# Attention loop on one core: interleaving of the next group's query projection with the compressed-score unit on PE, and placement of the modulation-accumulator clears on DVE

A Trainium2 kernel in raw Bass, reviewed for correctness before it was run.

## The reference

~~~python
import jax, jax.numpy as jnp
from jax import lax
import numpy as np
D_MODEL = 1024
BATCH = 1
SEQ = 512
DEPTH = 2
N_A_LAYERS = DEPTH // 2
N_B_LAYERS = DEPTH - N_A_LAYERS
CONV_WIDTH = 3
N_HEADS = 16
HEAD_DIM = D_MODEL // N_HEADS
N_KV_HEADS = 4
GQA_GROUP = N_HEADS // N_KV_HEADS
CMP_BLOCK = 32
CMP_STRIDE = 16
CMP_HIDDEN = 4 * HEAD_DIM
SEL_BLOCK = 64
SEL_TOP = 16
WINDOW = 512
Q_BLOCK = 128
N_EXPERTS = 16
N_GROUPS = 4
EXPERTS_PER_GROUP = N_EXPERTS // N_GROUPS
TOP_K = 2
D_FF_EXPERT = D_MODEL // 2
ALPHA = (2 * DEPTH) ** 0.25
BETA = (8 * DEPTH) ** -0.25
LN_EPS = 1e-5
NEG = -1e30
FORCE = 1e9
kernel_name = "hybrid_shortconv_nsa_yoco_moe"
def layer_norm(x, g, b):
    xf = x.astype(jnp.float32)
    mu = jnp.mean(xf, -1, keepdims=True)
    var = jnp.mean(jnp.square(xf - mu), -1, keepdims=True)
    y = (xf - mu) * lax.rsqrt(var + LN_EPS)
    return (y * g.astype(jnp.float32) + b.astype(jnp.float32)).astype(x.dtype)
def masked_softmax(s, mask, axis):
    s = jnp.where(mask, s, NEG)
    m = jnp.max(s, axis=axis, keepdims=True)
    e = jnp.where(mask, jnp.exp(s - m), 0.0)
    return e / jnp.maximum(jnp.sum(e, axis=axis, keepdims=True), 1e-30)
def short_conv_mixer(u, w_in, conv_w, conv_b, w_out):
    bch = u @ w_in
    b_gate, c_gate, h = jnp.split(bch, 3, axis=-1)
    z = c_gate * h
    z = lax.conv_general_dilated(
        z, conv_w[:, None, :], window_strides=(1,),
        padding=[(CONV_WIDTH - 1, 0)],
        dimension_numbers=("NWC", "WIO", "NWC"),
        feature_group_count=D_MODEL) + conv_b
    return (b_gate * z) @ w_out
def nsa_shared_kv(s, w_kv, cmp_pe, cmp_w1, cmp_b1, cmp_w2, cmp_b2):
    B, S, _ = s.shape
    kv = (s @ w_kv).reshape(B, S, 6, N_KV_HEADS, HEAD_DIM)
    kv = jnp.transpose(kv, (2, 0, 3, 1, 4))
    k_c, v_c, k_s, v_s, k_w, v_w = kv[0], kv[1], kv[2], kv[3], kv[4], kv[5]
    n_cmp = (S - CMP_BLOCK) // CMP_STRIDE + 1
    idx = jnp.arange(n_cmp)[:, None] * CMP_STRIDE + jnp.arange(CMP_BLOCK)[None, :]
    def compress(t, i):
        blocks = t[:, :, idx] + cmp_pe[i]
        flat = blocks.reshape(B, N_KV_HEADS, n_cmp, CMP_BLOCK * HEAD_DIM)
        hdn = jax.nn.gelu(flat @ cmp_w1[i] + cmp_b1[i])
        return hdn @ cmp_w2[i] + cmp_b2[i]
    kc = compress(k_c, 0)
    vc = compress(v_c, 1)
    n_sel = S // SEL_BLOCK
    ks = k_s.reshape(B, N_KV_HEADS, n_sel, SEL_BLOCK, HEAD_DIM)
    vs = v_s.reshape(B, N_KV_HEADS, n_sel, SEL_BLOCK, HEAD_DIM)
    pad = ((0, 0), (0, 0), (WINDOW, 0), (0, 0))
    kw = jnp.pad(k_w, pad)
    vw = jnp.pad(v_w, pad)
    return kc, vc, ks, vs, kw, vw
def nsa_mixer(u, w_qg, b_g, w_o, kc, vc, ks, vs, kw, vw):
    B, S, _ = u.shape
    f32 = jnp.float32
    qg = u @ w_qg
    q = qg[..., :N_HEADS * HEAD_DIM].reshape(B, S, N_KV_HEADS, GQA_GROUP, HEAD_DIM)
    q = jnp.transpose(q, (0, 2, 3, 1, 4)) * (HEAD_DIM ** -0.5)
    g = jax.nn.sigmoid((qg[..., N_HEADS * HEAD_DIM:] + b_g).astype(f32))
    g = jnp.transpose(g.reshape(B, S, N_KV_HEADS, GQA_GROUP, 3), (0, 2, 3, 1, 4))
    n_cmp = kc.shape[2]
    n_sel = ks.shape[2]
    cmp_start = jnp.arange(n_cmp) * CMP_STRIDE
    cmp_end = cmp_start + CMP_BLOCK - 1
    sel_start = jnp.arange(n_sel) * SEL_BLOCK
    overlap = jnp.clip(
        jnp.minimum(cmp_start[:, None] + CMP_BLOCK, sel_start[None, :] + SEL_BLOCK)
        - jnp.maximum(cmp_start[:, None], sel_start[None, :]), 0, None).astype(f32) / CMP_BLOCK
    n_top = min(SEL_TOP, n_sel)
    bi = jnp.arange(B)[:, None, None, None]
    hi = jnp.arange(N_KV_HEADS)[None, :, None, None]
    jsel = jnp.arange(n_sel)
    def block(i):
        s0 = i * Q_BLOCK
        qb = lax.dynamic_slice_in_dim(q, s0, Q_BLOCK, axis=3)
        gb = lax.dynamic_slice_in_dim(g, s0, Q_BLOCK, axis=3)
        t = s0 + jnp.arange(Q_BLOCK)
        sc = jnp.einsum("bhgqd,bhnd->bhgqn", qb, kc).astype(f32)
        pc = masked_softmax(sc, cmp_end[None, :] <= t[:, None], -1)
        o_c = jnp.einsum("bhgqn,bhnd->bhgqd", pc.astype(vc.dtype), vc)
        imp = jnp.einsum("bhgqn,nj->bhqj", pc, overlap)
        cur = t // SEL_BLOCK
        allowed = jsel[None, :] <= cur[:, None]
        forced = (jsel[None, :] == 0) | (jsel[None, :] == cur[:, None]) | (jsel[None, :] == cur[:, None] - 1)
        score = jnp.where(forced & allowed, FORCE, jnp.where(allowed, imp, NEG))
        top_val, top_idx = lax.top_k(score, n_top)
        sel_ok = top_val > 0.5 * NEG
        kg = ks[bi, hi, top_idx]
        vg = vs[bi, hi, top_idx]
        kpos = top_idx[..., None] * SEL_BLOCK + jnp.arange(SEL_BLOCK)
        ms = sel_ok[..., None] & (kpos <= t[None, None, :, None, None])
        ssel = jnp.einsum("bhgqd,bhqnkd->bhgqnk", qb, kg).astype(f32)
        ps = masked_softmax(ssel, ms[:, :, None], (-2, -1))
        o_s = jnp.einsum("bhgqnk,bhqnkd->bhgqd", ps.astype(vg.dtype), vg)
        kwb = lax.dynamic_slice_in_dim(kw, s0, WINDOW + Q_BLOCK, axis=2)
        vwb = lax.dynamic_slice_in_dim(vw, s0, WINDOW + Q_BLOCK, axis=2)
        wpos = s0 - WINDOW + jnp.arange(WINDOW + Q_BLOCK)
        mw = (wpos[None, :] <= t[:, None]) & (wpos[None, :] > t[:, None] - WINDOW) & (wpos[None, :] >= 0)
        sw = jnp.einsum("bhgqd,bhkd->bhgqk", qb, kwb).astype(f32)
        pw = masked_softmax(sw, mw, -1)
        o_w = jnp.einsum("bhgqk,bhkd->bhgqd", pw.astype(vwb.dtype), vwb)
        o = gb[..., 0:1] * o_c + gb[..., 1:2] * o_s + gb[..., 2:3] * o_w
        return o.astype(u.dtype)
    o = lax.map(block, jnp.arange(S // Q_BLOCK))
    o = jnp.transpose(o, (1, 0, 4, 2, 3, 5)).reshape(B, S, N_HEADS * HEAD_DIM)
    return o @ w_o
def grouped_moe(u, router_w, router_bias, w_gu, w_down):
    B, S, D = u.shape
    f32 = jnp.float32
    tok = u.reshape(-1, D)
    aff = jax.nn.softmax((tok @ router_w).astype(f32), axis=-1)
    biased = aff + router_bias.astype(f32)
    grp_score = lax.top_k(biased.reshape(-1, N_GROUPS, EXPERTS_PER_GROUP), TOP_K)[0].sum(-1)
    best = jnp.argmax(grp_score, axis=-1)
    in_grp = (jnp.arange(N_EXPERTS) // EXPERTS_PER_GROUP)[None, :] == best[:, None]
    _, idx = lax.top_k(jnp.where(in_grp, biased, NEG), TOP_K)
    w = jnp.take_along_axis(aff, idx, axis=-1)
    w = w / jnp.sum(w, -1, keepdims=True)
    comb = jnp.sum(jax.nn.one_hot(idx, N_EXPERTS, dtype=f32) * w[..., None], axis=-2)
    out = jnp.zeros_like(tok)
    for e in range(N_EXPERTS):
        gate, up = jnp.split(tok @ w_gu[e], 2, axis=-1)
        out = out + comb[:, e:e + 1].astype(tok.dtype) * ((jax.nn.silu(gate) * up) @ w_down[e])
    return out.reshape(B, S, D)
def setup_inputs(seed: int = 0) -> dict:
    key = jax.random.key(seed)
    ks = jax.random.split(key, 24)
    f32 = jnp.float32
    D = D_MODEL
    nrm = lambda k, shape, s: jax.random.normal(k, shape, f32) * s
    gate_pattern = jnp.repeat(jnp.array([0.0, 0.0, 1.0, 0.0, 0.0, 1.0], f32), D)
    return {
        "x": nrm(ks[0], (BATCH, SEQ, D), 1.0),
        "c": nrm(ks[1], (BATCH, D), 1.0),
        "ada_w": nrm(ks[2], (DEPTH, D, 6 * D), 0.1 * D ** -0.5),
        "ada_b": gate_pattern[None, :] + nrm(ks[3], (DEPTH, 6 * D), 0.02),
        "ln_g": 1.0 + nrm(ks[4], (DEPTH, 2, D), 0.02),
        "ln_b": nrm(ks[5], (DEPTH, 2, D), 0.02),
        "conv_w_in": nrm(ks[6], (N_A_LAYERS, D, 3 * D), D ** -0.5),
        "conv_w": nrm(ks[7], (N_A_LAYERS, CONV_WIDTH, D), CONV_WIDTH ** -0.5),
        "conv_b": nrm(ks[8], (N_A_LAYERS, D), 0.02),
        "conv_w_out": nrm(ks[9], (N_A_LAYERS, D, D), BETA * D ** -0.5),
        "w_kv": nrm(ks[10], (D, 6 * N_KV_HEADS * HEAD_DIM), D ** -0.5),
        "cmp_pe": nrm(ks[11], (2, CMP_BLOCK, HEAD_DIM), 0.02),
        "cmp_w1": nrm(ks[12], (2, CMP_BLOCK * HEAD_DIM, CMP_HIDDEN), (CMP_BLOCK * HEAD_DIM) ** -0.5),
        "cmp_b1": nrm(ks[13], (2, CMP_HIDDEN), 0.02),
        "cmp_w2": nrm(ks[14], (2, CMP_HIDDEN, HEAD_DIM), CMP_HIDDEN ** -0.5),
        "cmp_b2": nrm(ks[15], (2, HEAD_DIM), 0.02),
        "w_qg": nrm(ks[16], (N_B_LAYERS, D, N_HEADS * HEAD_DIM + 3 * N_HEADS), D ** -0.5),
        "b_g": nrm(ks[17], (N_B_LAYERS, 3 * N_HEADS), 0.02),
        "w_o": nrm(ks[18], (N_B_LAYERS, N_HEADS * HEAD_DIM, D), BETA * (N_HEADS * HEAD_DIM) ** -0.5),
        "router_w": nrm(ks[19], (D, N_EXPERTS), D ** -0.5),
        "router_bias": nrm(ks[20], (N_EXPERTS,), 0.01),
        "w_gu": nrm(ks[21], (DEPTH, N_EXPERTS, D, 2 * D_FF_EXPERT), D ** -0.5),
        "w_down": nrm(ks[22], (DEPTH, N_EXPERTS, D_FF_EXPERT, D), BETA * D_FF_EXPERT ** -0.5),
    }
def reference(x, c, ada_w, ada_b, ln_g, ln_b, conv_w_in, conv_w, conv_b, conv_w_out,
              w_kv, cmp_pe, cmp_w1, cmp_b1, cmp_w2, cmp_b2, w_qg, b_g, w_o,
              router_w, router_bias, w_gu, w_down):
    mod = jnp.einsum("bd,lde->lbe", jax.nn.silu(c), ada_w) + ada_b[:, None, :]
    shared = None
    for l in range(DEPTH):
        sh1, sc1, g1, sh2, sc2, g2 = jnp.split(mod[l][:, None, :], 6, axis=-1)
        u = x * (1.0 + sc1) + sh1
        if l < N_A_LAYERS:
            y = short_conv_mixer(u, conv_w_in[l], conv_w[l], conv_b[l], conv_w_out[l])
        else:
            if l == N_A_LAYERS:
                shared = nsa_shared_kv(x, w_kv, cmp_pe, cmp_w1, cmp_b1, cmp_w2, cmp_b2)
            lb = l - N_A_LAYERS
            y = nsa_mixer(u, w_qg[lb], b_g[lb], w_o[lb], *shared)
        x = layer_norm(ALPHA * x + g1 * y, ln_g[l, 0], ln_b[l, 0])
        u = x * (1.0 + sc2) + sh2
        y = grouped_moe(u, router_w, router_bias, w_gu[l], w_down[l])
        x = layer_norm(ALPHA * x + g2 * y, ln_g[l, 1], ln_b[l, 1])
    return x
_drawn_inputs = setup_inputs
def setup_inputs(seed=0):
    import zlib
    import numpy as np
    out = dict(_drawn_inputs(seed))
    spreads = {}
    factors = {'cmp_pe': 13.681, 'cmp_b1': 5.288, 'cmp_b2': 4.704, 'b_g': 26.675}
    for name, (base, spread) in spreads.items():
        noise = np.random.default_rng([zlib.crc32(name.encode()), seed]).standard_normal(out[name].shape)
        drawn = base * np.exp(spread * noise) if base else spread * noise
        out[name] = __import__('jax').numpy.asarray(drawn.astype(out[name].dtype))
    for name, factor in factors.items():
        out[name] = (out[name] * factor).astype(out[name].dtype)
    return out
~~~

## The kernel before

This version passed the check below.

Parts that the change does not touch are left out, as marked.

~~~python
from contextlib import ExitStack
import concourse.bass as bass
from concourse import mybir
F32 = mybir.dt.float32
F32R = mybir.dt.float32r
BF16 = mybir.dt.bfloat16
U32 = mybir.dt.uint32
ALU = mybir.AluOpType
ACT = mybir.ActivationFunctionType
AX_X = mybir.AxisListType.X
P = 128
BANK = 512
D = 1024
SEQ = 512
DEPTH = 2
KD = D // P
TT = SEQ // P
NH, HD, NKV = 16, 64, 4
GQA = NH // NKV
NCMP, CMP_STRIDE, CMP_BLOCK = 31, 16, 32
NE, NG, EPG, FF = 16, 4, 4, 512
ALPHA = (2 * DEPTH) ** 0.25
LN_EPS = 1e-5
NEG = -1e30
LEAST = 2.0 ** -125
BLK = 2048
NRAW = 6
NSPLIT = 3
NADA = 4
CAP = 128
LIMIT = CAP
EBLK = 6
SH1, SC1, G1, SH2, SC2, G2 = range(6)
C_CW, C_CB, C_B1, C_B2, C_PE, C_PES, C_AB = 0, 24, 32, 36, 45, 77, 109
def hybrid_trunk(nc, x, c, ada_w, ada_b, ln_g, ln_b, conv_w_in, conv_w, conv_b, conv_w_out,
# ... lines 36 to 43 left out
    cmp1 = [cmp_w1[i].rearrange("(k p) n -> p k n", p=P)[:, 8 * kh:8 * kh + 8, :]
            for i in range(2) for kh in range(2)]
    qw = [w_qg[0].rearrange("(k p) n -> p k n", p=P)[:, :, g * 2 * P:(g + 1) * 2 * P] for g in range(NKV)]
    ow = [cols4(w_o[0], kh, n * BANK) for n in range(2) for kh in range(2)]
    B_CONV = 0
    B_COUT = B_CONV + len(conv_in)
    B_MOE = [B_COUT + len(conv_out), 0]
    B_KV = B_MOE[0] + NE * EBLK
    B_KVG = [B_KV, B_KV + 2, B_KV + 6]
    B_CMP = [B_KV + 4, B_KV + 8]
    B_Q = B_KV + len(kv) + len(cmp1)
    B_O = B_Q + len(qw)
    B_MOE[1] = B_O + len(ow)
    B_END = B_MOE[1] + NE * EBLK
    def shape_block(ap, src):
        return ap.rearrange("p (k n) -> p k n", n=src.shape[2])
    with ExitStack() as ctx:
# ... lines 61 to 72 left out
        def sem(name):
            return ctx.enter_context(nc.semaphore(name))
# ... lines 75 to 88 left out
        KB = 1024
# ... lines 90 to 138 left out
        bank = [ctx.enter_context(nc.psum_tensor(f"bank{i}", [P, BANK], F32)) for i in range(3)]
        turned2 = ctx.enter_context(nc.psum_tensor("bank34", [P, 2 * BANK], F32))
        bank += [turned2[:, r * BANK:(r + 1) * BANK] for r in range(2)]
        bank += [ctx.enter_context(nc.psum_tensor("bank5", [P, BANK], F32))]
        turned4 = ctx.enter_context(nc.psum_tensor("bank67", [P, 2 * BANK], F32))
# ... lines 144 to 163 left out
        ROW_SLOT = {("mod", SC1): 1, ("mod", SH1): 2, ("g", 0): 1, ("b", 0): 2, ("mod", G1): 0,
                    ("mod", G2): 0}
        mod_order = [(l, v) for l in range(DEPTH) for v in (SC1, SH1, G1, SC2, SH2, G2)]
        R = {k: i for i, k in enumerate(row_plan)}
# ... lines 168 to 216 left out
        N_SMALL = 9
# ... lines 218 to 238 left out
        N_CONST = 6
        FOLD_MADE = 4
        class AdaPass:
            def __init__(self, j0, j1, ring, accs, bias, row_, n_ring, n_acc):
                self.j0, self.j1, self.ring, self.accs, self.bias, self.row = j0, j1, ring, accs, bias, row_
                self.n_ring, self.n_acc = n_ring, n_acc
                n = j1 - j0
                self.loaded = [Count(f"ada{j0}_in{i}", 16 * n * KD // n_ring) for i in range(n_ring)]
                self.cleared = Count("ada_cleared", n if bias is None else 1)
                self.bias_in, self.mac = Count(f"ada{j0}_bias_in", 16 * n), Count("ada_mac", n * KD)
                self.summed, self.row_made, self.stored = (Count("mod_sum", n), Count("mod_row", 2 * n),
                                                           Count("mod_stored", 16 * n))
# ... lines 251 to 255 left out
        PRO_BANK = ((3, 2), (7, 7))
# ... lines 257 to 331 left out
        ada_a = AdaPass(2, 8, ada, acc, bias0, modrow, NADA, 2)
        ada_b2 = AdaPass(8, 12, ada2, acc2, None, acc2, NADA, 4)
        def ada_loads(pool, s, j):
            l, v = mod_order[j]
            n = j - s.j0
            if s.bias is None:
                pool.wait_ge(*s.cleared.at(n + 1))
# ... lines 339 to 349 left out
        def mod_store(pool, s, j):
            pool.wait_ge(*s.row_made.at(2 * (j - s.j0 + 1)))
            row_ap = s.row[0:1, (j - s.j0) % s.n_acc, :] if s.bias is None else s.row[0:1, :]
            pool.dma_start(scratch["mods"][j:j + 1, :], row_ap).then_inc(s.stored.sem, 16)
        def mod_stored(pool, j):
            s = ada_a if j < ada_a.j1 else ada_b2
            pool.wait_ge(*s.stored.at(16 * (j - s.j0 + 1 if j < ada_a.j1 else 4)))
        def row_load(pool, key):
            kind, l, v = key
            if kind == "mod":
                j = mod_order.index((l, v))
                mod_stored(pool, j)
                src = scratch["mods"][j, :]
            else:
                src = (ln_g if kind == "g" else ln_b)[l, v]
            if row_count(key):
                pool.wait_ge(row_used[row_slot(key)], row_count(key))
            pool.dma_start(row(key), src.partition_broadcast(P)).then_inc(row_in[row_slot(key)], 16)
        def ada_clear(dve, s, n):
            if n >= s.n_acc:
                dve.wait_ge(*s.stored.at(16 * (n - s.n_acc + 1)))
            nc.vector.memset(s.accs[:, n % s.n_acc, :], 0.0).then_inc(s.cleared.sem, 1)
        def ada_macs(dve, s, t0, n):
            for t in range(t0, min(t0 + n, (s.j1 - s.j0) * KD)):
                j, k = t // KD, t % KD
                dve.wait_ge(*s.loaded[t % s.n_ring].at(16 * (t // s.n_ring + 1)))
                if k == 0 and s.bias is None and j + 1 < s.j1 - s.j0:
                    ada_clear(dve, s, j + 1)
                if k == 0:
                    dve.wait_ge(*s.bias_in.at(16 * (j + 1)))
                    if s.bias is not None and j >= s.n_acc:
                        dve.wait_ge(*s.summed.at(j - s.n_acc + 1))
                    if s.bias is not None and j == 0:
                        dve.wait_ge(*pro_cols.at(4))
                if t:
                    dve.wait_ge(*s.mac.at(t))
                a = s.accs[:, j % s.n_acc, :]
                nc.vector.scalar_tensor_tensor(out=a, in0=s.ring[:, t % s.n_ring, :], scalar=silu_c[:, k:k + 1],
                                               in1=a if k or s.bias is None else s.bias[:], op0=ALU.mult,
                                               op1=ALU.add).then_inc(s.mac.sem, 1)
        def mac_half_dve(dve, s, t, h):
            j, k = t // KD, t % KD
            if h == 0:
                dve.wait_ge(*s.loaded[t % s.n_ring].at(16 * (t // s.n_ring + 1)))
                if k == 0:
                    if j + 1 < s.j1 - s.j0:
                        ada_clear(dve, s, j + 1)
                    dve.wait_ge(*s.bias_in.at(16 * (j + 1)))
                if t:
                    dve.wait_ge(*s.mac.at(t))
            c_ = slice(h * BANK, (h + 1) * BANK)
            a = s.accs[:, j % s.n_acc, c_]
            m = nc.vector.scalar_tensor_tensor(out=a, in0=s.ring[:, t % s.n_ring, c_], scalar=silu_c[:, k:k + 1], in1=a,
                                               op0=ALU.mult, op1=ALU.add)
            if h == 1:
                m.then_inc(s.mac.sem, 1)
        def mod_sums(pe, s, j, banks):
            n = j - s.j0
            pe.wait_ge(*s.mac.at((n + 1) * KD))
            if n >= 1:
                pe.wait_ge(*s.row_made.at(2 * n))
            for h in range(2):
                m = nc.tensor.matmul(banks[h][0:1, :], ones_col[:, 0:1],
                                     s.accs[:, n % s.n_acc, h * BANK:(h + 1) * BANK], start=True, stop=True)
            m.then_inc(s.summed.sem, 1)
        def mod_rows(act, s, j, banks):
            n = j - s.j0
            act.wait_ge(*s.summed.at(n + 1))
            if n >= 1:
                act.wait_ge(*s.stored.at(16 * n))
            dst = s.row[0:1, n % s.n_acc, :] if s.bias is None else s.row[0:1, :]
            for h in range(2):
                nc.scalar.activation(dst[:, h * BANK:(h + 1) * BANK], banks[h][0:1, :],
                                     ACT.Copy).then_inc(s.row_made.sem, 1)
        class Turn:
            def __init__(self, ready=None, banks=(4, 5, 6, 7), split=True):
                self.banks = banks
                self.ready = ready or Count("turn_ready", TT)
                self.turned = Count("turn_turned", 2 * TT)
                self.hi, self.lo = Count("turn_hi", 2 * TT), Count("turn_lo", 2 * TT * split)
        def turn_pe_rows(pe, s, src, i):
            pe.wait_ge(*s.ready.at(i + 1))
            if i >= 2:
                pe.wait_ge(*s.lo.at(2 * i - 2))
            for k in range(KD):
                for r in range(2):
# ... lines 436 to 632 left out
        N_CIN = len(conv_in)
        MACS = (0, 0, 6, 4, 4, 4, 6, 6, 6, 4, 2, 2)
        MACS_LAST = (5, 9)
        SUM_AT = {5: 2, 7: 3, 8: 4, 10: 5}
        def conv_bank(g, m):
            return bank[4 + m if g == 1 else m]
        def conv_product(eng, g, m):
            if m < 3:
                eng.wait_ge(conv_mm, 3 * g + m + 1)
            else:
                eng.wait_ge(blk_used, conv_order.index((g, 1)) + 1)
        def conv_pe(pe):
            for b in range(N_CIN):
# ... lines 646 to 824 left out
        def front_rows_pool(pool, s):
# ... lines 826 to 828 left out
            row_load(pool, ("b", l, 0))
            mod_stored(pool, mod_order.index((l, SC2)))
            pool.dma_start(us[:, 1, :], scratch["mods"][mod_order.index((l, SC2)), :].partition_broadcast(P)
                           ).then_inc(s.pre_in.sem, 16)
        def front_pool(pool, s):
            l = s.l
            mod_stored(pool, mod_order.index((l, SH2)))
            pool.dma_start(brow[:], scratch["mods"][mod_order.index((l, SH2)), :].partition_broadcast(P)
                           ).then_inc(s.pre_in.sem, 16)
            for i, src in enumerate((scratch["mods"][mod_order.index((l, SC2)), :],
                                     scratch["mods"][mod_order.index((l, SH2)), :], ln_g[l, 0], ln_b[l, 0],
                                     ln_g[l, 1], ln_b[l, 1])):
                pool.dma_start(mod_r[KD * i:KD * (i + 1), :], src.rearrange("(k p) -> k p", p=P)).then_inc(s.pre_in.sem, 16)
# ... lines 842 to 850 left out
        POOL_ROWS = 2
# ... lines 852 to 870 left out
        PAIRS = NE // 2
# ... lines 872 to 921 left out
        IN_HALVES = ("xg_turned", "sg_made", "h_made", "h_turned", "ht_hi_made", "ht_lo_made")
# ... lines 923 to 998 left out
        def route_dve(dve, s):
            def go(ins):
                link(dve, dve_n, dve_step, ins)
            V = nc.vector
# ... lines 1003 to 1034 left out
        def picks_dve(dve, s):
            def go(ins):
                link(dve, dve_n, dve_step, ins)
            V = nc.vector
# ... lines 1039 to 1043 left out
        def counts_dve(dve, s):
            def go(ins):
                link(dve, dve_n, dve_step, ins)
            V = nc.vector
# ... lines 1048 to 1074 left out
        def pass_dve(dve, s):
            def go(ins):
                link(dve, dve_n, dve_step, ins)
            V = nc.vector
# ... lines 1079 to 1084 left out
        def far_dve(dve, s):
            def go(ins):
                link(dve, dve_n, dve_step, ins)
            V = nc.vector
# ... lines 1089 to 1242 left out
        HALF = FF // 2
# ... lines 1244 to 1446 left out
        OVER_STEPS = 6 + 2 * TT
# ... lines 1448 to 1513 left out
        def over_dve(dve, s):
# ... lines 1515 to 1517 left out
            V = nc.vector
# ... lines 1519 to 1666 left out
        END_BANKS = ((0, 1), (2, 3), (6, 7), (4, 5))
# ... lines 1668 to 1745 left out
        SEL, WIN = 0, 1
        HC = 2
        NC4 = NKV * NCMP
        VW = HD
        vsw = at("vsw", [P, 2, TT, NKV, VW], F32, S0)
        S1 = S0 + (2 * TT * NKV * VW * 4 + 31) // 32 * 32
        NF = NC4 + 1
        fl_lo = at("fl_lo", [P, 16, NF], F32R, S1 + 8 * KB)
# ... lines 1754 to 1756 left out
        craw = at("craw", [P, HC * P], F32, S1 + 7 * KB)
        q2 = at("q2", [P, 2, GQA, SEQ], F32R, S1)
        vo0 = at("vo0", [P, 2, SEQ], F32R, S1 + 16 * KB)
        prob = at("prob", [P, 3, SEQ], F32, S1 + 20 * KB)
        prob_t = at("prob_t", [P, 3, SEQ], F32, S1 + 26 * KB)
        k2 = at("k2", [P, NKV, 4, SEQ], F32R, V0)
        vo = at("vo", [P, NKV, 4, SEQ], F32R, V0)
        w2 = at("w2", [P, 2, HC, HD], F32, S1)
        h1 = at("h1", [P, 2, HC, NC4], F32, S1 + KB)
# ... lines 1766 to 1771 left out
        def anew(name, shape, dt=F32):
# ... lines 1773 to 1777 left out
            return at(name, shape, dt, here)
        kc2_hi = anew("kc2_hi", [P, NKV, 32], F32R)
        kc2_lo = anew("kc2_lo", [P, NKV, 32], F32R)
        causal = anew("causal", [P, SEQ], BF16)
        causal_c = anew("causal_c", [P, TT, 32], BF16)
        gates = anew("gates", [P, TT, NH, 3])
        bg = at("bg", [P, 3 * NH], F32, C0)
        has_c = at("has_c", [P, 1], F32, C0 + 192)
        vc = anew("vc", [P, NKV, HD])
        snm = at("snm", [P, 4, 2], F32, C0 + 224)
        cmax = at("cmax", [P, TT, GQA], F32, C0 + 256)
        asum = at("asum", [P, 4, 2], F32, C0 + 320)
        rsum = at("rsum", [P, 4, 2], F32, C0 + 352)
        assert aat[0] <= A0 + 4 * KB
        vcz = at("vcz", [P, NKV, GQA, HD], F32, A0 + 4 * KB)
        prob_c = at("prob_c", [P, TT, GQA, 32], F32, A0 + 8 * KB)
        prob_ct = at("prob_ct", [P, SEQ], F32, A0 + 10 * KB)
        vb2 = at("vb2", [P, HD], F32, S1 + 3 * KB + 512)
# ... lines 1796 to 1803 left out
        gate_copied, gate_turned = sem("gate_copied"), sem("gate_turned")
        q_mm, q_hi, q_lo = sem("q_mm"), sem("q_hi"), sem("q_lo")
        x_saved = sem("x_saved")
        def kv_first_pe(pe):
# ... lines 1808 to 1889 left out
        def k_copies(sp, g):
            sp.wait_ge(kv_klo, 2 * g)
            for part in range(2):
                for h in range(2):
                    for o in range(2):
                        sp.dma_start(k2[o * HD:(o + 1) * HD, h:NKV:2, 2 * part + g - 1, :].bitcast(F32),
                                     kst[h * HD:(h + 1) * HD, 2 * part:2 * part + 2, :].bitcast(F32)).then_inc(k_in.sem, 16)
        def v_dve(dve, g):
# ... lines 1898 to 1905 left out
        FL_OPS = 17
        FL_PARTS = [(h, half, q) for h in range(NKV) for half in range(2) for q in range(2)]
# ... lines 1908 to 1969 left out
        def compress_out_pe(pe, i):
# ... lines 1971 to 1978 left out
            else:
                for h in range(NKV):
                    for hc in range(HC):
                        mm = nc.tensor.matmul(bank[3][0:NCMP, h * HD:(h + 1) * HD],
# ... lines 1983 to 2007 left out
        def vc_dve(dve):
            dve.wait_ge(kc_mm, 2)
            nc.vector.tensor_tensor(vc[0:NCMP, :, :], bank[3][0:NCMP, 0:NKV * HD].rearrange("p (h d) -> p h d", d=HD),
                                    bc(vb2[0:NCMP, :], [NCMP, NKV, HD], 1), ALU.add).then_inc(kc_made, 1)
        SCALE = HD ** -0.5
        def gate_pe(pe):
# ... lines 2014 to 2019 left out
        def q_pe(pe):
            pe.wait_ge(kv_klo, 4)
            for c_ in range(2):
# ... lines 2023 to 2029 left out
                for k in range(KD):
                    q_part_pe(pe, 0, c_, k)
        def q_bank(g, c_):
            return bank[7] if g else bank[c_]
        def q_part_pe(pe, g, c_, k):
            b = B_Q + g
            if k == 0:
# ... lines 2037 to 2039 left out
                elif g:
                    pe.wait_ge(q_lo, 4 * g + 2 * c_)
                if g >= 2 and c_ == 0:
                    pe.wait_ge(*ada_b2.row_made.at(2 * (g - 1)))
            cols = slice(2 * k * P + c_ * P, 2 * k * P + (c_ + 1) * P)
            m = mm3(q_bank(g, c_)[:], w_hi[:, b % NSPLIT, cols], w_lo[:, b % NRAW, cols], u_hi[:, k, :], u_lo[:, k, :],
# ... lines 2046 to 2057 left out
        def q_heads_dve(dve, g, c_):
            for h in range(2):
                dve.wait_ge(q_hi, 4 * g + 2 * c_ + h + 1)
                part, other = slice(h * HD, (h + 1) * HD), slice((1 - h) * HD, (2 - h) * HD)
                nc.vector.scalar_tensor_tensor(out=q2[other, g % 2, 2 * c_ + h, :], in0=q_bank(g, c_)[part, :],
                                               scalar=SCALE, in1=q2[part, g % 2, 2 * c_ + h, :].bitcast(F32),
                                               op0=ALU.mult, op1=ALU.subtract).then_inc(q_lo, 1)
        def wg_act(act):
            act.wait_ge(wg_in, 16)
# ... lines 2067 to 2079 left out
        def q_dve(dve):
            dve.wait_ge(gate_turned, 1)
            dve.wait_ge(att_in, 16 * 3)
            nc.vector.tensor_tensor(gates[:].rearrange("p i h j -> p i (h j)"),
                                    bank[7][:, 0:TT * 48].rearrange("p (i n) -> p i n", n=48),
                                    bc(bg[:], [P, TT, 48], 1), ALU.add).then_inc(gate_sum, 1)
            dve.wait_ge(x_saved, 16 * TT)
            dve.wait_ge(*turn_q.turned.at(2 * TT))
            ada_clear(dve, ada_b2, 0)
            dve.wait_ge(gate_sig, 1)
            dve.wait_ge(att_const, 8)
            nc.vector.tensor_scalar(gates[:, 0, :, 0:1], gates[:, 0, :, 0:1], has_c[:, 0:1], None, ALU.mult
                                    ).then_inc(gate_made, 1)
            q_heads_dve(dve, 0, 0)
            q_heads_dve(dve, 0, 1)
        NUG = 1 + 5 * GQA
        NU = NKV * NUG
        NSG = 1 + 5 * GQA // 2
        NS = NKV * NSG
        PIECES = (((SEL, 3, 0),), ((WIN, 3, 0),), ((SEL, 1, 0), (WIN, 1, 2 * P)),
                  ((SEL, 0, 0), (SEL, 2, P)), ((WIN, 0, 0), (WIN, 2, P)))
        (att_s, att_nm, att_exp, att_rec, att_sc, att_t, att_tc, att_v, att_oh, att_olo, half_sum) = (
            sem("att_" + n) for n in ("s", "nm", "exp", "rec", "sc", "t", "tc", "v", "oh", "olo", "half"))
        attc_sub, vcz_made = sem("attc_sub"), sem("vcz_made")
        def unit(u):
            g, j = divmod(u, NUG)
            step = (j - 1) // 2
            return g, step // 5 * 2 + (j - 1) % 2, step % 5, u - g - 1
        def is_cmp(u):
            return u % NUG == 0
        def units_of(s):
            g, j = divmod(s, NSG)
            return [NUG * g] if j == 0 else [NUG * g + 2 * j - 1, NUG * g + 2 * j]
        def scores_pe(pe, u):
            g, hh_, kind, n = unit(u)
            o = bank[u % 3]
            if u >= 3:
                pe.wait_ge(att_exp, u - 2)
            if is_cmp(u):
                pe.wait_ge(q_lo, 4 * (g + 1))
                nc.tensor.matmul(o[:], identb[:], causal_c[:].unsqueeze(2).to_broadcast([P, TT, GQA, 32]), start=True,
                                 stop=False, skip_group_check=True)
                for i in range(TT):
                    for h in range(GQA):
                        o_ = o[:, (i * GQA + h) * 32:(i * GQA + h + 1) * 32]
                        q = q2[:, g % 2, h, i * P:(i + 1) * P]
                        nc.tensor.matmul(o_, q, kc2_hi[:, g, :], start=False, stop=False, skip_group_check=True)
                        m = nc.tensor.matmul(o_, q, kc2_lo[:, g, :], start=False, stop=(i == TT - 1 and h == GQA - 1),
                                             skip_group_check=True)
            else:
                for br, i, c0 in PIECES[kind]:
                    w = (i + 1) * P
                    q = q2[:, g % 2, hh_, i * P:(i + 1) * P]
                    nc.tensor.matmul(o[:, c0:c0 + w], q, k2[:, g, br, 0:w], start=True, stop=False)
                    m = nc.tensor.matmul(o[:, c0:c0 + w], q, k2[:, g, 2 + br, 0:w], start=False, stop=True)
            m.then_inc(att_s, 1)
        def turn_pe_unit(pe, u):
            g, hh_, kind, n = unit(u)
            if is_cmp(u) or hh_ % 2 == 0:
                after(pe, att_tc, u)
            pe.wait_ge(att_sc, u + 1)
            for k in range(TT):
                if is_cmp(u):
                    m = nc.tensor.transpose(bank[3][:, k * P:(k + 1) * P],
                                            prob_c[:, k, :, :].rearrange("p h n -> p (h n)"), ident[:])
                    continue
                for r in range(2):
                    rows_ = slice(r * HD, (r + 1) * HD)
                    c0 = (hh_ % 2 * TT + k) * HD
                    m = nc.tensor.transpose(bank[3 + r][:, c0:c0 + HD], prob[rows_, n % 3, k * P:(k + 1) * P],
                                            ident[rows_, rows_])
            m.then_inc(att_t, 1)
        def values_pe(pe, us_):
            g, hh_, kind, n = unit(us_[0])
            pair = 2 * g + hh_ // 2
            o = bank[5 + pair % 2]
            pe.wait_ge(att_tc, us_[1] + 1)
            if kind == 0:
                if pair >= 2:
                    pe.wait_ge(att_olo, pair - 1)
                for x in range(2):
                    nc.tensor.matmul(o[x * HD:(x + 1) * HD, :], vcz[:, g, hh_ + x, :], prob_ct[:], start=True, stop=False,
                                     skip_group_check=True)
            for q, (br, i, c0) in enumerate(PIECES[kind]):
                for k in range(i + 1):
                    for x in range(2):
                        m = nc.tensor.matmul(o[x * HD:(x + 1) * HD, i * P:(i + 1) * P], vsw[:, br, k, g, :],
                                             prob_t[:, (n + x) % 3, c0 + k * P:c0 + (k + 1) * P], start=False,
                                             stop=(kind == 4 and q == 1 and k == i), skip_group_check=True)
            m.then_inc(att_v, 1)
        def v_chunk(k, part):
            return vo0[:, part, :] if k == 0 else vo[:, (k - 1) // 2, (k - 1) % 2 * 2 + part, :]
        def o_hi_act(act, pair):
            act.wait_ge(att_v, 5 * pair + 5)
            nc.scalar.activation(v_chunk(pair, 0), bank[5 + pair % 2][:], ACT.Copy).then_inc(att_oh, 1)
        def o_lo_dve(dve, pair):
            dve.wait_ge(att_oh, pair + 1)
            nc.vector.tensor_tensor(v_chunk(pair, 1), bank[5 + pair % 2][:], v_chunk(pair, 0).bitcast(F32), ALU.subtract
                                    ).then_inc(att_olo, 1)
        def pair_ended(s):
            if 0 <= s < NS and s % NSG in (5, 10):
                return [2 * (s // NSG) + s % NSG // 10]
            return []
        MOD_STEPS = (NSG - 1, 2 * NSG - 1, 3 * NSG - 1, 3 * NSG + 1)
        TAIL_STEP = 3 * NSG + 2
        O_STEPS = (36, 38, 40)
        EARLY_TILE = 40
        def mod_sum_pe(pe, n):
            pe.wait_ge(*ada_b2.mac.at((n + 1) * KD))
            pe.wait_ge(q_lo, min(4 * (n + 2), NH))
            if n:
                pe.wait_ge(*ada_b2.row_made.at(2 * n))
            for h in range(2):
                m = nc.tensor.matmul(bank[7][32 * h:32 * h + 1, :], ones_col[:, 0:1],
                                     acc2[:, n, h * BANK:(h + 1) * BANK], start=True, stop=True, skip_group_check=True)
            m.then_inc(half_sum, 1)
        def mod_sum_act(act, n):
            act.wait_ge(half_sum, n + 1)
            for h in range(2):
                nc.scalar.activation(acc2[0:1, n, h * BANK:(h + 1) * BANK], bank[7][32 * h:32 * h + 1, :], ACT.Copy
                                     ).then_inc(ada_b2.row_made.sem, 1)
            mod_store(act, ada_b2, 8 + n)
        wo = Proj("wo", B_O, (0, 1, 2, 7, 3, 4, 5, 6))
        def out_tile_pe(pe, n, kh, i):
            b = B_O + 2 * n + kh
            if i == 0:
                pe.wait_ge(lo_done, b + 1)
            if n == 0 and kh == 0:
                if i == 3:
                    pe.wait_ge(lo_done, b + 1)
                    pe.wait_ge(*ada_b2.row_made.at(8))
                else:
                    pe.wait_ge(att_exp, NU)
            if n == 1 and kh == 0 and i == 0:
                pe.wait_ge(att_tc, NU)
                cols_pe(pe, moes[1])
            if n == 1 and kh == 0 and i == TT - 1:
                pe.wait_ge(*moes[1].pre.at(1))
            o = bank[wo.banks[4 * n + i]]
            wh = w_hi[:, b % NSPLIT, :].rearrange("p (k n) -> p k n", k=4)
            wl = w_lo[:, b % NRAW, :].rearrange("p (k n) -> p k n", k=4)
            t = slice(i * P, (i + 1) * P)
            for kk in range(4):
                k = 4 * kh + kk
                if n == 0 and i == (0 if kh else 3):
                    pe.wait_ge(att_olo, k + 1)
                m = mm3(o[:], v_chunk(k, 0)[:, t], v_chunk(k, 1)[:, t], wh[:, kk, :], wl[:, kk, :],
                        start=(k == 0), stop=(k == KD - 1))
            if i == (TT - 1 if n or kh else TT - 2):
                m.then_inc(blk_used, 1)
            elif kh == 1:
                m.then_inc(wo.mm.sem, 1)
        def attention_pe(pe):
            pe.wait_ge(att_const, 8)
            pe.wait_ge(kv_v, 8)
            pe.wait_ge(*k_in.at(16 * 16))
            pe.wait_ge(vcz_made, 1 + GQA)
            for s in range(NS):
                g, j = divmod(s, NSG)
                q_parts = [2 * (j % 5) + k for k in range(2)] if g + 1 < NKV and j % 5 != 4 and j < 9 else []
                for u in units_of(s):
                    scores_pe(pe, u)
                if s >= TAIL_STEP:
                    for u in units_of(s - 1):
                        turn_pe_unit(pe, u)
                if s >= 2 and (s - 2) % NSG:
                    values_pe(pe, units_of(s - 2))
                if 1 <= s < TAIL_STEP:
                    for u in units_of(s - 1):
                        turn_pe_unit(pe, u)
                for k in q_parts:
                    q_part_pe(pe, g + 1, j // 5, k)
                if s in MOD_STEPS:
                    mod_sum_pe(pe, MOD_STEPS.index(s))
                if s == EARLY_TILE:
                    out_tile_pe(pe, 0, 0, 3)
            out_tile_pe(pe, 0, 0, 0)
            for u in units_of(NS - 1):
                turn_pe_unit(pe, u)
            values_pe(pe, units_of(NS - 2))
            out_tile_pe(pe, 0, 0, 1)
            values_pe(pe, units_of(NS - 1))
            out_tile_pe(pe, 0, 0, 2)
            for n, kh in ((0, 1), (1, 0), (1, 1)):
                for i in range(TT):
                    out_tile_pe(pe, n, kh, i)
        def exp_act(act, u):
            g, hh_, kind, n = unit(u)
            if is_cmp(u):
                act.wait_ge(attc_sub, g + 1)
                nc.scalar.activation(prob_c[:], prob_c[:], ACT.Exp).then_inc(att_exp, 1)
                return
            act.wait_ge(att_nm, u - g)
            if n >= 3:
                act.wait_ge(att_t, n - 3 + 1 + (n - 3) // (NUG - 1) + 1)
            for q, (br, i, c0) in enumerate(PIECES[kind]):
                w = (i + 1) * P
                m = nc.scalar.activation(prob[:, n % 3, c0:c0 + w], bank[u % 3][:, c0:c0 + w], ACT.Exp,
                                         bias=snm[:, u % 4, q:q + 1], scale=-1.0, accum_out=asum[:, u % 4, q:q + 1])
            m.then_inc(att_exp, 1)
        def probs_act(act, u):
            g, hh_, kind, n = unit(u)
            act.wait_ge(att_t, u + 1 if is_cmp(u) else u + 2 - hh_ % 2)
            if is_cmp(u):
                if g >= 1:
                    act.wait_ge(att_v, 5 * (2 * g - 1) + 1)
                dst, src = prob_ct[:], bank[3]
            else:
                if n >= 3:
                    act.wait_ge(att_v, (n - 3) // 2 + 1)
                dst = prob_t[:, n % 3, :].rearrange("p (k r q) -> p k r q", k=TT, r=2)
                src = turned2[:].rearrange("p (r x k q) -> p x k r q", r=2, x=2, k=TT)[:, hh_ % 2, :, :, :]
            nc.scalar.activation(dst, src, ACT.Copy).then_inc(att_tc, 1)
        def attention_act(act):
            for s in range(NS + 3):
                g, j = divmod(s, NSG)
                if g + 1 < NKV and j in (4, 9):
                    q_heads_act(act, g + 1, j // 5)
                if s < NS:
# ... lines 2299 to 2305 left out
                if s in MOD_STEPS:
                    mod_sum_act(act, MOD_STEPS.index(s))
                if s in O_STEPS:
                    split_hi(act, B_O + O_STEPS.index(s))
        def max_dve(dve, u):
            g, hh_, kind, n = unit(u)
            dve.wait_ge(att_s, u + 1)
            o = bank[u % 3]
            if is_cmp(u):
                s_ = o[:].rearrange("p (i h n) -> p i h n", h=GQA, n=32)
                if g >= 1:
                    dve.wait_ge(att_t, u - NUG + 1)
                link(dve, dve_n, dve_step, nc.vector.tensor_reduce(cmax[:], s_, AX_X, ALU.max))
                nc.vector.tensor_tensor(prob_c[:], s_, bc(cmax[:], [P, TT, GQA, 32], 3), ALU.subtract
                                        ).then_inc(attc_sub, 1)
                return
            for q, (br, i, c0) in enumerate(PIECES[kind]):
                w = (i + 1) * P
                m = nc.vector.tensor_tensor_reduce(out=o[:, c0:c0 + w], in0=o[:, c0:c0 + w], in1=causal[:, SEQ - w:],
                                                   scale=-1.0, scalar=-NEG, op0=ALU.add, op1=ALU.min,
                                                   accum_out=snm[:, u % 4, q:q + 1])
            m.then_inc(att_nm, 1)
        def recip_dve(dve, u):
            g, hh_, kind, n = unit(u)
            dve.wait_ge(att_exp, u + 1)
            if is_cmp(u):
                link(dve, dve_n, dve_step, nc.vector.tensor_reduce(cmax[:], prob_c[:], AX_X, ALU.add))
                link(dve, dve_n, dve_step, nc.vector.reciprocal(cmax[:], cmax[:]))
                nc.vector.tensor_tensor(cmax[:], cmax[:], gates[:, :, GQA * g:GQA * (g + 1), 0], ALU.mult
                                        ).then_inc(att_rec, 1)
            else:
                q = len(PIECES[kind])
                nc.vector.reciprocal(rsum[:, u % 4, 0:q], asum[:, u % 4, 0:q]).then_inc(att_rec, 1)
        def attention_dve(dve):
            dve.wait_ge(gate_made, 1)
            for s in range(NS + 3):
                g, j = divmod(s, NSG)
                if s < NS:
                    for u in units_of(s):
                        max_dve(dve, u)
                    for h, u in enumerate(units_of(s)):
                        if s < 4 * KD:
                            mac_half_dve(dve, ada_b2, s, h)
                        recip_dve(dve, u)
                    if s < 4 * KD and j == 0:
                        mac_half_dve(dve, ada_b2, s, 1)
                if g + 1 < NKV and j in (4, 9):
                    q_heads_dve(dve, g + 1, j // 5)
                if s == 1:
                    split_lo(dve, B_Q + 3)
                if s - 1 in O_STEPS:
                    split_lo(dve, B_O + O_STEPS.index(s - 1))
                for pair in pair_ended(s - 2):
                    o_lo_dve(dve, pair)
        def scale_pool(pool, u):
            g, hh_, kind, n = unit(u)
            pool.wait_ge(att_rec, u + 1)
            if is_cmp(u):
                m = nc.gpsimd.tensor_tensor(prob_c[:], prob_c[:], bc(cmax[:], [P, TT, GQA, 32], 3), ALU.mult)
            else:
                for q, (br, i, c0) in enumerate(PIECES[kind]):
                    part = prob[:, n % 3, c0:c0 + (i + 1) * P]
                    gate = gates[:, i, GQA * g + hh_, 1 + br:2 + br]
                    m = nc.gpsimd.tensor_scalar(part, part, rsum[:, u % 4, q:q + 1], gate, ALU.mult, ALU.mult)
            m.then_inc(att_sc, 1)
        def attention_pool(pool):
            pool.wait_ge(*turn_q.ready.at(TT))
            nc.gpsimd.memset(vcz[:], 0.0).then_inc(vcz_made, 1)
            pool.wait_ge(vcz_made, 1)
            pool.wait_ge(kc_made, 3)
            for r in range(GQA):
                nc.gpsimd.tensor_copy(vcz[32 * r:32 * r + NCMP, :, r, :], vc[0:NCMP, :, :]).then_inc(vcz_made, 1)
            for u in range(NU):
                scale_pool(pool, u)
        def att_pe(pe):
            kv_pe(pe, 0)
            kv_pe(pe, 1)
            compress_pe(pe, 0, 0)
            compress_pe(pe, 0, 1)
            kv_pe(pe, 2)
            pe.wait_ge(fl_lo_made, 2 * FL_OPS)
            turn_pe_rows(pe, turn_q, xt[:, 0, :], 0)
            pe.wait_ge(kv_v, 6)
            turn_pe_rows(pe, turn_q, xt[:, 1, :], 1)
            compress_pe(pe, 1, 0)
            turn_pe_rows(pe, turn_q, xt[:, 2, :], 2)
# ... lines 2392 to 2488 left out
        def att_sp(sp):
# ... lines 2490 to 2505 left out
            for j in range(8, 12):
                ada_loads(sp, ada_b2, j)
            sp.wait_ge(*ada_b2.mac.at(4 * KD))
            for b in range(4):
                load_block(sp, B_O + b, ow[b])
            sp.wait_ge(*ada_b2.stored.at(16 * 4))
            for i in range(TT):
                sp.dma_start(xt[:, i, :], scratch["x"][i * P:(i + 1) * P, :]).then_inc(x_back, 16)
# ... lines 2514 to 2629 left out
_INS = ['x', 'c', 'ada_w', 'ada_b', 'ln_g', 'ln_b', 'conv_w_in', 'conv_w', 'conv_b', 'conv_w_out', 'w_kv', 'cmp_pe',
        'cmp_w1', 'cmp_b1', 'cmp_w2', 'cmp_b2', 'w_qg', 'b_g', 'w_o', 'router_w', 'router_bias', 'w_gu', 'w_down']
def kernel(**inputs):
# ... lines 2633 to 2637 left out
    for name in _INS:
        a = _np.ascontiguousarray(inputs[name])
        arrays[f"in_{name}_dram"] = a
        args.append(nc.dram_tensor(f"in_{name}_dram", a.shape, F32, kind="ExternalInput").ap())
    out = nc.dram_tensor("out_0_dram", (1, SEQ, D), F32, kind="ExternalOutput").ap()
    scratch = {name: nc.dram_tensor(f"scratch_{name}", shape, F32, kind="Internal").ap() for name, shape in
# ... lines 2644 to 2649 left out
~~~

## The change

The change fills PE idle time at the start of each head group. The compressed-score unit now goes head by head, so it can start once heads 0 and 1 of the group are split. Three k-steps of the next group's query projection are issued between its heads, and the remaining k-steps are spread by a table, `Q_PARTS`. On DVE, the clears of modulation accumulators 1 to 3 leave the head of the multiply-accumulate step for `CLEAR_STEPS`, which come after the reciprocals and so off the critical path.

~~~diff
--- before.py
+++ after.py
@@ -391,10 +391,8 @@
             j, k = t // KD, t % KD
             if h == 0:
                 dve.wait_ge(*s.loaded[t % s.n_ring].at(16 * (t // s.n_ring + 1)))
                 if k == 0:
-                    if j + 1 < s.j1 - s.j0:
-                        ada_clear(dve, s, j + 1)
                     dve.wait_ge(*s.bias_in.at(16 * (j + 1)))
                 if t:
                     dve.wait_ge(*s.mac.at(t))
             c_ = slice(h * BANK, (h + 1) * BANK)
@@ -2115,18 +2113,22 @@
             o = bank[u % 3]
             if u >= 3:
                 pe.wait_ge(att_exp, u - 2)
             if is_cmp(u):
-                pe.wait_ge(q_lo, 4 * (g + 1))
+                pe.wait_ge(q_lo, 4 * g + 2)
                 nc.tensor.matmul(o[:], identb[:], causal_c[:].unsqueeze(2).to_broadcast([P, TT, GQA, 32]), start=True,
                                  stop=False, skip_group_check=True)
-                for i in range(TT):
-                    for h in range(GQA):
+                for h in range(GQA):
+                    if h >= 2:
+                        pe.wait_ge(q_lo, 4 * g + h + 1)
+                    for i in range(TT):
                         o_ = o[:, (i * GQA + h) * 32:(i * GQA + h + 1) * 32]
                         q = q2[:, g % 2, h, i * P:(i + 1) * P]
                         nc.tensor.matmul(o_, q, kc2_hi[:, g, :], start=False, stop=False, skip_group_check=True)
                         m = nc.tensor.matmul(o_, q, kc2_lo[:, g, :], start=False, stop=(i == TT - 1 and h == GQA - 1),
                                              skip_group_check=True)
+                    if g + 1 < NKV and h < GQA - 1:
+                        q_part_pe(pe, g + 1, 0, h)
             else:
                 for br, i, c0 in PIECES[kind]:
                     w = (i + 1) * P
                     q = q2[:, g % 2, hh_, i * P:(i + 1) * P]
@@ -2179,8 +2181,9 @@
         def pair_ended(s):
             if 0 <= s < NS and s % NSG in (5, 10):
                 return [2 * (s // NSG) + s % NSG // 10]
             return []
+        CLEAR_STEPS = (1, KD + 1, 2 * KD + 1)
         MOD_STEPS = (NSG - 1, 2 * NSG - 1, 3 * NSG - 1, 3 * NSG + 1)
         TAIL_STEP = 3 * NSG + 2
         O_STEPS = (36, 38, 40)
         EARLY_TILE = 40
@@ -2228,28 +2231,33 @@
             if i == (TT - 1 if n or kh else TT - 2):
                 m.then_inc(blk_used, 1)
             elif kh == 1:
                 m.then_inc(wo.mm.sem, 1)
+        Q_PARTS = {1: (3, 4, 5), 2: (6,), 3: (7,), 5: (0, 1), 6: (2, 3), 7: (4, 5), 8: (6, 7)}
         def attention_pe(pe):
             pe.wait_ge(att_const, 8)
             pe.wait_ge(kv_v, 8)
             pe.wait_ge(*k_in.at(16 * 16))
             pe.wait_ge(vcz_made, 1 + GQA)
             for s in range(NS):
                 g, j = divmod(s, NSG)
-                q_parts = [2 * (j % 5) + k for k in range(2)] if g + 1 < NKV and j % 5 != 4 and j < 9 else []
+                q_parts = Q_PARTS.get(j, ()) if g + 1 < NKV else ()
                 for u in units_of(s):
                     scores_pe(pe, u)
                 if s >= TAIL_STEP:
                     for u in units_of(s - 1):
                         turn_pe_unit(pe, u)
                 if s >= 2 and (s - 2) % NSG:
                     values_pe(pe, units_of(s - 2))
+                if j == 1:
+                    for k in q_parts:
+                        q_part_pe(pe, g + 1, 0, k)
                 if 1 <= s < TAIL_STEP:
                     for u in units_of(s - 1):
                         turn_pe_unit(pe, u)
-                for k in q_parts:
-                    q_part_pe(pe, g + 1, j // 5, k)
+                if j > 1:
+                    for k in q_parts:
+                        q_part_pe(pe, g + 1, j // 5, k)
                 if s in MOD_STEPS:
                     mod_sum_pe(pe, MOD_STEPS.index(s))
                 if s == EARLY_TILE:
                     out_tile_pe(pe, 0, 0, 3)
@@ -2348,8 +2356,10 @@
                             mac_half_dve(dve, ada_b2, s, h)
                         recip_dve(dve, u)
                     if s < 4 * KD and j == 0:
                         mac_half_dve(dve, ada_b2, s, 1)
+                    if s in CLEAR_STEPS:
+                        ada_clear(dve, ada_b2, 1 + CLEAR_STEPS.index(s))
                 if g + 1 < NKV and j in (4, 9):
                     q_heads_dve(dve, g + 1, j // 5)
                 if s == 1:
                     split_lo(dve, B_Q + 3)
~~~

## The check

The check is the build for the chip, then a run in the instruction-level simulator with its race detector on. The run must end, and the outputs must be finite and agree with the reference within bounds. The ways it can end:

A. it passes
B. a data race: two accesses to the same memory (SBUF, PSUM or DRAM) that nothing orders, a PSUM bank conflict among them
C. a semaphore race: a wait that different increments can meet, or an increment or clear that is not ordered with a wait and can change what the wait sees
D. deadlock or hang: instructions wait on each other for ever, whether the build finds the cycle, the simulator stops, or the run times out
E. NaN or inf turns up in an output or on the way
F. wrong values: finite, but they differ from the reference by more than the check allows
G. a read of memory that was never written or still holds another tile's data, or an access out of bounds
H. the build refuses the kernel: no space, an operand or instruction that the hardware rules do not allow, or a check of the builder such as low-precision accumulation
I. the chip stops the program with an error

## The review, before the run

**Deadlock through the earlier projection (most risk).** `q_part_pe(pe, g + 1, 0, 0)` now runs inside `scores_pe`, before `m.then_inc(att_s, 1)` and before that step's values and transposes. Its waits must therefore be met without PE's own step.
- For g=1 (s=11, u=21) the visible waits are `q_lo` ≥ 8 and `row_made` ≥ 2.
- DVE makes `q_lo` 8 at s=9, from PE's projection ending at j=8.
- `row_made` 2 comes from `mod_sum_act` 0 at ACT step 10. Its `half_sum` is issued by PE at the end of step 10, after `mac` 8 (DVE s=7) and `q_lo` 8.
- The second exponential of step 10 (n=19) needs `att_t` ≥ 18, unit 17, which PE turns in step 10. If ACT copies the previous step's transposes, units 17 and 18 need `att_v` 7 and 8. `values_pe` of steps 7 and 8 gives these in PE steps 9 and 10.
- No edge leads into PE step 11. For g=2 the shape is the same: `q_lo` 12 at s=20 and `row_made` 4 from step 21.
- At s=0 the projection needs block B_Q+1 split. `attention_dve` splits only B_Q+3 and the O blocks, so B_Q+1 belongs before the loop.

The ACT loop body and parts of `q_part_pe` are omitted. The argument assumes that ACT copies the transposes of step s-1 (or older) in step s. `range(NS + 3)` and the `att_v` waits suit that.

**Weaker entry wait, `q_lo` ≥ 4g+2.** `q_heads_dve` gives head h the count 4g+h+1. Heads 0 and 1 are covered by 4g+2, and heads 2 and 3 wait for 4g+3 and 4g+4. DVE waits on `q_hi` first, so ACT's half of `q2` is ordered as well. Later units of the group run after the h=3 wait on the same in-order engine.

**Bank 0 at g=0.** `q_bank(0, c_)` is bank 0 for heads 0 and 1 and bank 1 for heads 2 and 3. Unit 0 writes only bank 0, which `q_lo` ≥ 2 has freed. DVE may still read bank 1, but unit 1 comes after `q_lo` ≥ 4. No collision.

**Bank 7.** It holds the projections for g≥1 and the modulation sums. `mod_sum_pe` waits for the evacuated heads, and the next group's k=0 waits for `row_made`. The gate sum's read of bank 7 precedes `gate_sig`, which DVE awaits before making any `q_lo`. Even `q_lo` ≥ 2 therefore orders that read.

**Open accumulation groups.** The score group sits in bank `u % 3` while the projection group is open in bank 7. The Trainium skill's PSUM page limits a starting matmul's clear to its own bank, so neither clears the other's bits. Open groups in different banks already overlapped before this change.

**Loop order inside the score unit.** Each element still receives the mask, then `kc2_hi`, then `kc2_lo`. The last matmul is still h=3, i=3, with `stop`. No projection follows h=3, and `m` is local, so `att_s` marks the right instruction.

**Projection coverage.** c_=0 takes k=0,1,2 in the score unit, 3,4,5 at j=1, 6 at j=2 and 7 at j=3. c_=1 takes 0 to 7 over j=5..8. Every k runs once and in order, finishing before the head splits at j=4 and j=9. g=3 issues none.

**Accumulator clears.** Clear 0 stays in `q_dve`; clears 1, 2, 3 fall at s=1, 9, 17, and first use is at s=8, 16, 24. That makes four increments of `cleared`, in order on DVE. `ada_loads` waits for `cleared` n+1 before the bias load, and DVE waits for `bias_in`, so memset, DMA and first accumulate are chained. The clears need no `stored` wait because n<4. Loads for t=7 and t=15 already follow `mac` 4 and 12 if the four-slot ring gates them, so SP is not held in a cycle.

**Shapes, dtypes, space.** No allocation, operand or access pattern changes.

The least trust goes to the `row_made` wait inside the score unit, because part of its chain is out of view.

Chances: A 0.89, B 0.03, C 0.01, D 0.04, E 0.005, F 0.01, G 0.005, H 0.01, I 0.00.

Forecast: A.

## The result

The version passed the check. It also gave the right result on a Trainium2 chip.

## An earlier try

An earlier version of this change failed with a data race:

~~~text
PsumBankConflict: PSUM bank conflict (core 0): PE WRITE(bank0) and the earlier Activation READ(bank0) both use PSUM bank 0, partitions 0-31, and nothing orders them: the earlier instruction is Activation instruction #445 and engine PE is only synchronized with Activation instructions through #443. Two engines may not access one 2048-byte PSUM bank within the same 32-partition quadrant at the same time, reads included and whether or not their bytes overlap (here partitions 0-63 on Activation and 0-127 on PE): the bank is one single-ported RAM per partition and the hardware does not arbitrate. On trn2 the NEFF runs to completion and NRT reports TRAINIUM_NC_ERROR_TYPE_PSUM_COLLISION (NRT_EXEC_COMPLETED_WITH_ERR, code 1004), a colliding read can return corrupted data and a colliding Activation or DVE write is mostly dropped; measured for every pairing of a PE write, an Activation read or write and a DVE read or write in one block, clean across quadrants and across banks. Order the two with a semaphore wait, or put them on different banks. (neuron-cc's scheduler fences such pairs, in a pass concourse does not run; Tile serializes the accesses to each PSUM bank.)
[cut]
~~~

From that version to this one:

~~~diff
--- before.py
+++ after.py
@@ -2108,22 +2108,24 @@
         def units_of(s):
             g, j = divmod(s, NSG)
             return [NUG * g] if j == 0 else [NUG * g + 2 * j - 1, NUG * g + 2 * j]
         def scores_pe(pe, u):
             g, hh_, kind, n = unit(u)
             o = bank[u % 3]
             if u >= 3:
                 pe.wait_ge(att_exp, u - 2)
             if is_cmp(u):
+                pe.wait_ge(q_lo, 4 * g + 2)
                 nc.tensor.matmul(o[:], identb[:], causal_c[:].unsqueeze(2).to_broadcast([P, TT, GQA, 32]), start=True,
                                  stop=False, skip_group_check=True)
                 for h in range(GQA):
-                    pe.wait_ge(q_lo, 4 * g + h + 1)
+                    if h >= 2:
+                        pe.wait_ge(q_lo, 4 * g + h + 1)
                     for i in range(TT):
                         o_ = o[:, (i * GQA + h) * 32:(i * GQA + h + 1) * 32]
                         q = q2[:, g % 2, h, i * P:(i + 1) * P]
                         nc.tensor.matmul(o_, q, kc2_hi[:, g, :], start=False, stop=False, skip_group_check=True)
                         m = nc.tensor.matmul(o_, q, kc2_lo[:, g, :], start=False, stop=(i == TT - 1 and h == GQA - 1),
                                              skip_group_check=True)
                     if g + 1 < NKV and h < GQA - 1:
                         q_part_pe(pe, g + 1, 0, h)
             else:
~~~

## Which parts matter

Each of these was run through the same check:

- the change without its part at lines 395 to 396 (from `if j + 1 < s.j1 - s.j0:`) of the kernel before: passed the check

## Why

**The entry wait and bank 0.** This place separated the failing try from the passing version; the diff between them touches nothing else. `q_bank(0, c_)` returns `bank[c_]`, so in group 0 the products of heads 0 and 1 lie in bank 0. Unit 0 also writes `bank[u % 3]`, which is bank 0, and `if u >= 3` gives it no `att_exp` wait. The mask matmul covers all 128 partitions of `o[:]`.

The earlier try put `pe.wait_ge(q_lo, 4 * g + h + 1)` inside the head loop, after that matmul. The mask write then had no wait on `q_lo`. The tool reported PE writing bank 0, partitions 0-127, against an Activation read of partitions 0-63. That range fits head 0, since `part` in `q_heads_dve` is 64 partitions per head. The body of `q_heads_act` is left out, so this identification is an inference.

The passing version puts `pe.wait_ge(q_lo, 4 * g + 2)` before the mask. In group 0 this asks for two `q_lo` increments, one per head in bank 0. DVE makes each one only after `dve.wait_ge(q_hi, 4 * g + 2 * c_ + h + 1)`. Activation's reads, which that semaphore stands for, and DVE's reads of bank 0 are therefore both behind the wait.

A count of `4 * g + 1` would leave head 1, partitions 64-127, unordered against the mask; not run. For g of 1 or more the projection uses bank 7, and bank 0 is guarded by `pe.wait_ge(att_exp, u - 2)`. The bank hazard therefore belongs to group 0 only.

**Heads 2 and 3.** `if h >= 2: pe.wait_ge(q_lo, 4 * g + h + 1)` covers their `q2` data. Unit 1 writes bank 1, where those heads' products lie in group 0, and PE reaches it only after the wait for `4 * g + 4`.

**Bank 7 from inside the score unit.** The score unit's waits now put the projection of group 1 behind `q_lo` 2 instead of 4. The printed `elif g: pe.wait_ge(q_lo, 4 * g + 2 * c_)` in `q_part_pe` would still ask for 4 there, but the condition before it is left out. If it does not apply, the two increments in between concern bank 1. The gate sum's read of bank 7 comes before `dve.wait_ge(gate_sig, 1)`, which precedes every `q_lo`. For later groups `pe.wait_ge(*ada_b2.row_made.at(2 * (g - 1)))` keeps the projection behind Activation's copies of the modulation sums. `mod_sum_pe` runs at steps 10, 21, 32 and 34, and projections end at j=8 of each of the first three groups, so the two never interleave. The starting matmul in bank 7 clears only its own bank's bits, as the Trainium skill's PSUM page states, so the score group open in bank 0 keeps its sums.

**Coverage.** The score unit issues k=0,1,2. `Q_PARTS` gives 3,4,5, then 6, then 7 for the first half and 0 to 7 for the second. Calling `q_part_pe` after h=3 as well would have repeated k=3; not run.

**Clears.** Clears 1, 2 and 3 fall at steps 1, 9 and 17, and first use is at steps 8, 16 and 24. `ada_loads` waits on `cleared`, and DVE waits on `bias_in`. Putting clear n after step `n * KD` would make DVE wait at `bias_in` for a load that waits for a clear later in DVE's own order; not run.

The run that kept lines 395 to 396 also passed, with accumulators 1 to 3 cleared twice. Removing them is therefore not what makes the version correct. A likely reason is that SP's in-order loads, held by the ring, delay each bias load past both clears; the load code is left out.

**Not settled.** Activation's step body and parts of `q_part_pe` are left out, so the absence of a cycle through `row_made` rests on the passing run more than on printed lines. No run isolates `Q_PARTS` or the bank 7 waits.

## On a chip

This version also gave the right result on a Trainium2 chip, so little stays open beyond other timings. The Trainium skill's "PSUM — Partial Sum Buffer" page says a collision is not arbitrated, and that near the edge of the overlap a read can be wrong without any error. One good chip run would therefore not replace the ordering by `q_lo`, which rests on the code.

## The review in hindsight

The forecast of A was right. Two steps decided the place that had broken the earlier try: "Heads 0 and 1 are covered by 4g+2" and "Unit 0 writes only bank 0, which `q_lo` ≥ 2 has freed." The review mapped `q_bank(0, c_)` to banks 0 and 1 and compared that with the bank that unit 0 writes, where no `att_exp` wait exists.

One step was thin. The review used the `q_hi` wait to order "ACT's half of `q2`", but did not say that the same wait also closes Activation's read of bank 0. That read is the one the tool named in the earlier try. `dve.wait_ge(q_hi, ...)` in `q_heads_dve` closes both, so the conclusion stands.

The place given the least trust was the `row_made` wait. It held. The entry wait, where the position of one line decided between a race and a pass, was treated as a smaller risk. The clear analysis was sound, and the run with lines 395 to 396 kept does not contradict it.

## What to carry to other kernels

When one wait at the head of a unit is split into finer waits per item, list everything the old wait protected: the data read and also the PSUM bank about to be written. Any instruction left in front of the finer waits, such as a mask or a starting matmul, must itself come after a wait covering every read or write still pending in that bank within the 32-partition quadrants it touches, on every other engine. Check the first trip by itself, because the steady-state guard (`if u >= 3`) does not apply there.
